# A change to a kernel

A Trainium2 kernel in Tile. Each change is traced through the code before it is run; then its result is given, and at the end why.

## The inputs

From the reference program:

~~~python
D_MODEL = 1024
BATCH = 1
SEQ = 512
DEPTH = 2
CHUNK = 64
Q_BLOCK = 128
MEM_LEN = 256
N_MIXERS = 2
ROPE_THETA = 500000.0
LN_EPS = 1e-5
DEEPNORM_ALPHA = (2.0 * DEPTH) ** 0.25
DEEPNORM_BETA = (8.0 * DEPTH) ** -0.25
DIFF_HEADS = 8
DIFF_HEAD_DIM = 64
DIFF_ROPE_DIM = DIFF_HEAD_DIM // 4
MLA_HEADS = 8
MLA_Q_RANK = 256
MLA_KV_RANK = 256
MLA_ROPE_DIM = 32
MLA_NOPE_DIM = 96
MLA_V_DIM = 128
IDX_HEADS = 16
IDX_DIM = 64
IDX_ROPE_DIM = IDX_DIM // 4
IDX_TOPK_MAX = 256
MEM_HEADS = 4
MEM_HEAD_DIM = D_MODEL // MEM_HEADS
N_GROUPS = 4
EXPERTS_PER_GROUP = 4
N_EXPERTS = N_GROUPS * EXPERTS_PER_GROUP
EXPERT_TOP_K = 2
EXPERT_FF = 512
N_DIFF_LAYERS = (DEPTH + 1) // 2
N_DSA_LAYERS = DEPTH // 2
kernel_name = "hybrid_diff_dsa_hmoe_deepnorm_encoder"
~~~

The reference program's inputs, by name, type and shape:

~~~text
x: float32 [1, 512, 1024]
mem: float32 [1, 256, 1024]
positions: int32 [1, 512]
a_w_in: float32 [1, 1024, 3072]
a_lambda: float32 [1, 4, 64]
a_subln_g: float32 [1, 128]
a_w_out: float32 [1, 1024, 1024]
b_w_in: float32 [1, 1024, 624]
b_q_norm_g: float32 [1, 256]
b_kv_norm_g: float32 [1, 256]
b_w_uq: float32 [1, 256, 1024]
b_w_qidx: float32 [1, 256, 1024]
b_w_uk: float32 [1, 8, 256, 96]
b_w_uv: float32 [1, 8, 256, 128]
b_w_out: float32 [1, 1024, 1024]
mem_w_kv: float32 [1024, 2048]
xa_w_q: float32 [2, 1024, 1024]
xa_w_out: float32 [2, 1024, 1024]
moe_w_group: float32 [2, 1024, 4]
moe_b_group: float32 [2, 4]
moe_w_expert: float32 [2, 1024, 16]
moe_b_expert: float32 [2, 16]
moe_w_gate: float32 [2, 16, 1024, 512]
moe_w_up: float32 [2, 16, 1024, 512]
moe_w_down: float32 [2, 16, 512, 1024]
ln_g: float32 [2, 3, 1024]
ln_b: float32 [2, 3, 1024]
~~~

## The kernel

This version passes the check below. Parts that the changes do not touch are left out, as marked.

~~~python
import math
import re
from contextlib import ExitStack
import numpy as np
import concourse.bass as bass
import concourse.tile as tile
from concourse import mybir
from concourse._compat import with_exitstack
from concourse.masks import make_identity
F32 = mybir.dt.float32
F32R = mybir.dt.float32r
F16 = mybir.dt.float16
BF16 = mybir.dt.bfloat16
I32 = mybir.dt.int32
AF = mybir.ActivationFunctionType
ALU = mybir.AluOpType
AX = mybir.AxisListType
ENG = mybir.EngineType
P = 128
D = 1024
KD = D // P
S = 512
NT = S // P
MEM = 256
FF = 512
NE = 16
CHUNK = 64
EPS = 1e-5
ALPHA = (2.0 * 2) ** 0.25
NEG = -1.0e30
TOPK = 128
CAP = 128
NONE = 600
BIG = 4096.0
NX = 6
S0 = 2
DBL = (5, 11)
HP = 400
FILL = [["q2"], ["v1", "q3"], ["q4"], ["v2", "q5"], ["m0", "q6"], ["v3", "q7"], ["m1", "m2"], ["m3"]]
NFIRST = 3
NSEC = 4
SCH = 1
PREST = 2
EX = 9
DSA0 = ("P0", "P1", "F0 P2", "F1 P3")
DSA = ("F2 q0 F3 q1 s0 s1 q2 s2 q3 s3 u0 u1 u2 u3 "
       "k0 k1 k2 k3 k4 k5 k6 k7 v0 v1 v2 v3 x1 a0 x2 a1 x3 a2 a3")
LNS = 768
TG = 2
TLNS = 1024
TMAN = {mybir.EngineType.DVE}
SCT = 4
RTB = 12
WB = 6
RB = 3
MDEP = 6
TWO_PI = 2.0 * math.pi
C1 = 6.28125
C2 = float(np.float32(np.round((TWO_PI - C1) * 2.0 ** 19) / 2.0 ** 19))
C3 = float(np.float32(TWO_PI - C1 - C2))
RMAGIC = 1.5 * 2.0 ** 23
PI_IN = 3.1415925
IF_ENG = [ENG.PE, ENG.DVE, ENG.Activation, ENG.Pool, ENG.SP]
@with_exitstack
def encoder(ctx: ExitStack, tc: tile.TileContext, I, out, taps=None):
    nc = tc.nc
    taps = taps or {}
    const = ctx.enter_context(tc.tile_pool(name="const", bufs=1))
    sb = ctx.enter_context(tc.tile_pool(name="sb", bufs=2))
    ps = ctx.enter_context(tc.tile_pool(name="ps", bufs=2, space=bass.MemoryType.PSUM))
    dr = ctx.enter_context(tc.tile_pool(name="dr", bufs=1, space=bass.MemoryType.DRAM))
    def mm(name):
        return ps.tile([P, 512], F32, tag="mm", name=name, bufs=2)
    def tp(name):
        return ps.tile([P, 512], F32, tag="tp", name=name, bufs=2)
    def sc2(name):
        return ps.tile([P, 1024], F32, tag="sc", name=name, bufs=2)
    BUFS = dict(a=3, b=2, c=2, d=2, e=2, f=2, g=2)
    def t4(tag, name, shape=None, dtype=F32):
        return sb.tile(shape or [P, 1024], dtype, tag=tag, name=name, bufs=BUFS[tag])
    def t2(tag, name, shape=None, dtype=F32):
        return sb.tile(shape or [P, 512], dtype, tag=tag, name=name, bufs=BUFS[tag])
    def act8(name, shape, dtype=F32R):
        return sb.tile(shape, dtype, tag="act", name=name, bufs=8)
    def w8(name, shape, dtype=F32R):
        return sb.tile(shape, dtype, tag="W", name=name, bufs=WB)
    def r8(name, shape):
        return sb.tile(shape, F32, tag="R", name=name, bufs=RB)
    class Tall:
        def __init__(self, name, dtype=F32R):
            self.t = [act8(f"{name}{q}", [P, 4, S], dtype) for q in range(2)]
        def __call__(self, k, c=slice(0, S)):
            return self.t[k // 4][:, k % 4, c]
    def small(name, shape, dtype=F32, bufs=2):
        return sb.tile(shape, dtype, tag="_" + re.sub(r"\d+", "", name), name=name, bufs=bufs)
    def tap(name, t_ap):
        if name in taps:
            nc.sync.dma_start(taps[name], t_ap)
    ctx.enter_context(tc.manual_schedule(engines={ENG.SP, ENG.Pool}))
    ident = const.tile([P, P], F32, name="ident")
    make_identity(nc, ident)
    junk = const.tile([P, 1024], BF16, name="junk")
    iota = sb.tile([P, P], F32, tag="e", name="iotaw", bufs=BUFS["e"])
    nc.gpsimd.iota(iota, pattern=[[1, P]], base=0, channel_multiplier=0, allow_small_or_imprecise_dtypes=True)
    iota16 = const.tile([P, P], F16, name="iota16")
    nc.vector.tensor_copy(iota16, iota)
    pidx = const.tile([P, 1], F32, name="pidx")
    nc.gpsimd.iota(pidx, pattern=[[0, 1]], base=0, channel_multiplier=1, allow_small_or_imprecise_dtypes=True)
    tokf = const.tile([P, NT], F32, name="tokf")
    for t in range(NT):
        nc.vector.tensor_scalar(tokf[:, t:t + 1], pidx, float(t * P - NONE), None, op0=ALU.add)
    iotab = const.tile([P, P], F32, name="iotab")
    nc.vector.tensor_scalar(iotab, iota, BIG, None, op0=ALU.add)
    tri = const.tile([P, P], BF16, name="tri")
    nc.vector.tensor_scalar(tri, iota, pidx, None, op0=ALU.is_gt)
    iota_w = iota
    iota = const.tile([P, NE], F32, name="iota")
    nc.vector.tensor_copy(iota, iota_w[:, 0:NE])
    tie = const.tile([P, 4, 4], F32, name="tie")
# ... lines 120 to 122 left out
    ones_b = const.tile([P, P], BF16, name="ones_b")
    nc.vector.memset(ones_b, 1.0)
    mrow = const.tile([1, P], BF16, name="mrow")
    nc.vector.memset(mrow[:, 0:CHUNK], NEG)
    nc.vector.memset(mrow[:, CHUNK:P], 0.0)
    mcol = const.tile([1, P], BF16, name="mcol")
    nc.vector.memset(mcol[:, 0:CHUNK], 0.0)
    nc.vector.memset(mcol[:, CHUNK:P], 1.0)
    posi = const.tile([P, NT], I32, name="posi")
    nc.gpsimd.dma_start(posi, I["positions"].rearrange("o (t p) -> p (o t)", p=P))
    CS = const.tile([P, NT, 32], F32, name="CS")
    SN = const.tile([P, NT, 32], F32, name="SN")
    CSD = const.tile([P, NT, 16], F32, name="CSD")
    SND = const.tile([P, NT, 16], F32, name="SND")
    def rope_tables():
        fr = const.tile([P, 16], F32, name="fr")
# ... lines 139 to 141 left out
        posf = const.tile([P, NT], F32, name="posf")
# ... lines 143 to 162 left out
        nc.vector.tensor_copy(SND, SN.rearrange("p t (n s) -> p t n s", s=2)[:, :, :, 0])
    def rsqrt(x, n, name, mul, add):
        v = small("rsv" + name, [P, n])
        y = small("rsy" + name, [P, n])
# ... lines 167 to 170 left out
        nc.vector.tensor_scalar(yi, v.bitcast(I32), 1, None, op0=ALU.logical_shift_right)
# ... lines 172 to 179 left out
        return y
    def wsplit(raw, hi, lo, scale=None, chunks=1, eng=nc.vector):
        if scale is None:
            n = raw.shape[1] // chunks
            for c in (slice(j * n, j * n + n) for j in range(chunks)):
                nc.scalar.activation(hi[:, c], raw[:, c], AF.Copy)
                eng.tensor_tensor(lo[:, c], raw[:, c], hi[:, c].bitcast(F32), op=ALU.subtract)
        else:
            for k in range(raw.shape[1]):
                nc.scalar.activation(hi[:, k], raw[:, k], AF.Copy, scale=scale(k))
                nc.vector.scalar_tensor_tensor(lo[:, k], raw[:, k], scale(k), hi[:, k].bitcast(F32),
                                               op0=ALU.mult, op1=ALU.subtract)
        return hi, lo
    class Stream:
        def __init__(self):
            self.units, self.raw, self.n = [], {}, 0
        def add(self, name, src, shape=(P, 8, 256), scale=None, alloc=w8, depth=RB):
            loads = src if callable(src) else (lambda raw: [(raw, src)])
            self.units.append((name, loads, list(shape), scale, alloc, depth))
        def ahead(self, depth, q=nc.sync):
            for m in range(self.n, min(self.n + depth, len(self.units))):
                if m not in self.raw:
                    nm, loads, shape, _, alloc, _ = self.units[m]
                    self.raw[m] = r8(f"{nm}r", shape)
                    for sl, src in loads(self.raw[m]):
                        q.dma_start(sl, src)
        def get(self, name, chunks=1, eng=nc.vector):
            n = self.n
            nm, _, shape, scale, alloc, depth = self.units[n]
            assert nm == name, (nm, name)
            self.ahead(1)
            W = wsplit(self.raw[n], alloc(name + "h", shape), alloc(name + "l", shape), scale, chunks, eng)
            self.n += 1
            self.ahead(depth)
            return W
    U = Stream()
    def ts(t):
        return slice(t * P, (t + 1) * P)
    def mm3(o, terms):
        n = len(terms)
        for i, (lh, ll, rh, rl) in enumerate(terms):
            nc.tensor.matmul(o, lh, rh, start=i == 0, stop=False)
            nc.tensor.matmul(o, lh, rl, start=False, stop=False)
            nc.tensor.matmul(o, ll, rh, start=False, stop=i == n - 1)
    def split_evac(hi, lo, src):
        nc.scalar.activation(hi, src, AF.Copy)
        nc.vector.tensor_sub(lo, src, hi.bitcast(F32))
    def to_T(src, hT, t, name, halves=False):
        if halves:
            pts = [mm(f"{name}{q}") for q in range(2)]
# ... lines 230 to 243 left out
    def rope(dst, src, cs, sn, n, half, name):
        c = cs.unsqueeze(1).to_broadcast([P, n, 2 * half])
        t1 = small("rpa", [P, n, 2 * half], bufs=1)
        t2 = small("rpb", [P, n, 2 * half], bufs=1)
        nc.vector.tensor_tensor(t1, src, c, op=ALU.mult)
        nc.vector.tensor_tensor(t2[:, :, 0:half], src[:, :, half:],
                                sn[:, 0:half].unsqueeze(1).to_broadcast([P, n, half]), op=ALU.mult)
        nc.vector.tensor_tensor(t2[:, :, half:], src[:, :, 0:half],
                                sn[:, half:].unsqueeze(1).to_broadcast([P, n, half]), op=ALU.mult)
        nc.vector.tensor_tensor(dst, t1, t2, op=ALU.add)
    gb_cache = {}
    def load_gb(i, j, q=nc.gpsimd):
        g = t4("a", f"g{i}{j}")
        q.dma_start(g, I["ln_g"][i, j].partition_broadcast(P))
        b = t4("a", f"b{i}{j}")
        q.dma_start(b, I["ln_b"][i, j].partition_broadcast(P))
        return g, b
    last_sq = [None]
    def ln_stats(hx, sums, name, eps=EPS):
        nmu = small(name + "m", [P, 1])
        if len(sums) == 2:
            nc.vector.tensor_scalar(nmu, sums[0], sums[1], -1.0 / D, op0=ALU.add, op1=ALU.mult)
        else:
            nc.vector.tensor_scalar(nmu, sums[0], -1.0 / D, None, op0=ALU.mult)
        ss = small(name + "s", [P, 1])
        last_sq[0] = nc.scalar.activation(junk, hx, AF.Square, bias=nmu, accum_out=ss)
        return nmu, rsqrt(ss, 1, name, 1.0 / D, eps)
    def ln_scale(hx, nmu, gb):
        nc.vector.scalar_tensor_tensor(hx, hx, nmu, gb[0], op0=ALU.add, op1=ALU.mult)
    last_shift = [None]
    def ln_shift(hx, rstd, gb, n=LNS):
        c = slice(0, n)
        last = nc.vector.scalar_tensor_tensor(hx[:, c], hx[:, c], rstd, gb[1][:, c], op0=ALU.mult, op1=ALU.add)
        if n < D:
            c = slice(n, D)
            nc.gpsimd.tensor_scalar(hx[:, c], hx[:, c], rstd, None, op0=ALU.mult)
            nc.gpsimd.tensor_tensor(hx[:, c], hx[:, c], gb[1][:, c], op=ALU.add)
        last_shift[0] = last
    def wq4(ap, q):
        return ap[:, q * 256:(q + 1) * 256].rearrange("(k p) n -> p k n", p=P)
    def out_proj(oT, src, ij, name, after, R=None, pre=None):
# ... lines 285 to 287 left out
        for hf in range(2):
            W = [U.get(f"{name}w{hf}{q}") for q in range(2)]
            for t in range(NT):
# ... lines 291 to 300 left out
                if hf == 1:
# ... lines 302 to 307 left out
                    if pre:
                        pre(t)
    def reload(src, name, tags="abcd", q=nc.gpsimd, t0=0):
        hx = []
        for t, tag in enumerate(tags, t0):
            x = t4(tag, f"{name}{t}")
            q.dma_start(x, src[ts(t), :])
            hx.append(x)
        return hx
    def diff_attention(x_ap):
        w_in = I["a_w_in"][0]
        hT = (Tall("xTh"), Tall("xTl"))
# ... lines 320 to 335 left out
        nlam = const.tile([P, 1], F32, name="nlam")
# ... lines 337 to 343 left out
        def qk_proj(h):
            W = U.get(f"wqk{h}") if h else W0
# ... lines 346 to 378 left out
        def v_proj(g):
            W = U.get(f"wv{g}")
            vs[g] = t4("b", f"V{g}", [P, NT, 256])
            for th in range(2):
                pv = mm(f"pv{g}{th}")
                for u in range(2):
                    c = ts(2 * th + u)
                    mm3(pv[:, u * 256:(u + 1) * 256],
                        [(hT[0](k, c), hT[1](k, c), W[0][:, k, :], W[1][:, k, :]) for k in range(8)])
                nc.any.tensor_copy(vs[g][:, 2 * th:2 * th + 2, :], pv.rearrange("p (u n) -> p u n", u=2))
        def attend(h):
            V = vs[h // 2][:, :, ts(h % 2)]
            Q, K = qkT[h][:, 0], qkT[h][:, 1]
# ... lines 392 to 444 left out
    mk_d = dr.tile([4, P, 2, MEM], F32, name="mk_d")
    mv_d = dr.tile([4, P, 2, MEM], F32, name="mv_d")
    memT = []
    def mem_T():
        mh = w8("memTh", [P, 8, MEM])
        ml = w8("memTl", [P, 8, MEM])
        for u in range(2):
            mt = t4("d", f"mem{u}")
            nc.sync.dma_start(mt, I["mem"][0, u * P:(u + 1) * P, :])
            pt = sc2(f"mT{u}")
            for k in range(8):
                nc.tensor.transpose(pt[:, k * P:(k + 1) * P], mt[:, k * P:(k + 1) * P], ident)
            v = pt.rearrange("p (k n) -> p k n", k=8)
            split_evac(mh[:, :, ts(u)], ml[:, :, ts(u)], v)
        memT.extend([mh, ml])
    def mem_kv(h):
# ... lines 461 to 463 left out
        W = U.get(f"mwk{h}")
# ... lines 465 to 472 left out
        W = U.get(f"mwv{h}")
# ... lines 474 to 481 left out
    def mem_attention(i, hT):
        oT = (Tall(f"xoTh{i}"), Tall(f"xoTl{i}"))
        Qs = {}
        def q_proj(h):
            nm = f"{i}{h}"
            W = U.get(f"xwq{nm}")
            Q = Qs[h] = t4("a", f"xQ{nm}", [P, 2, S])
            o = [mm(f"xq{nm}{dt}") for dt in range(2)]
            for hf in range(2):
                c = slice(hf * 256, hf * 256 + 256)
                for dt in range(2):
                    mm3(o[dt][:, c], [(W[0][:, k, ts(dt)], W[1][:, k, ts(dt)], hT[0](k, c), hT[1](k, c))
                                      for k in range(8)])
            for dt in range(2):
                nc.any.tensor_copy(Q[:, dt, :], o[dt])
        def attend(h):
            nm = f"{i}{h}"
            Q = Qs[h]
# ... lines 500 to 538 left out
    h_d = dr.tile([S, D], F32, name="h_d")
    acc_d = dr.tile([S, D], F32, name="acc_d")
# ... lines 541 to 562 left out
        return dict(w=wg, c=rc, lg=small(f"lgs{i}", [P, NT, 20]), lp=None, rank=small(f"rk{i}", [P, NT, 20]),
                    gsel=small(f"rg{i}", [P, NT, 4]), sel=small(f"rs{i}", [P, NT, NE], BF16))
    def router_part(R, t, hf, x, nm):
        pt = tp(f"hTf{nm}")
        for j in range(4):
            nc.tensor.transpose(pt[:, ts(j)], x[:, ts(j)], ident)
        xT = t2("e", f"hTs{nm}")
# ... lines 570 to 593 left out
        nc.vector.scalar_tensor_tensor(R["sel"][:, t].rearrange("p (a b) -> p a b", a=4),
                                       rank[:, 4:20].rearrange("p (a b) -> p a b", a=4), 1.5,
                                       gsel.unsqueeze(2).to_broadcast([P, 4, 4]), op0=ALU.is_lt, op1=ALU.mult)
    def router(i, R):
        lg = R["lg"]
        V = nc.vector
        n_ = [0]
        def T(shape, dtype=F32):
            n_[0] += 1
            if shape[1:] == [NT, NE] and dtype == F32:
                return sb.tile(shape, dtype, tag="rt", name=f"rt{i}_{n_[0]}", bufs=RTB)
            return sb.tile(shape, dtype, tag=f"rt{n_[0]}", name=f"rt{i}_{n_[0]}", bufs=1)
        def bc(x, n):
            return x.unsqueeze(2).to_broadcast([P, NT, n])
# ... lines 608 to 615 left out
        pos0 = T([P, NT, S0])
# ... lines 617 to 627 left out
        val, prm = T([P, NE]), T([P, NE])
# ... lines 629 to 631 left out
        who = []
# ... lines 633 to 661 left out
        for oh in (oh1, oh2):
# ... lines 663 to 669 left out
        gate = T([P, NT])
        V.tensor_reduce(gate, gd, axis=AX.X, op=ALU.add)
# ... lines 672 to 675 left out
        cv = [T([P, NT, 3]), T([P, NT, 3])]
# ... lines 677 to 681 left out
        for k, oh in enumerate((oh1, oh2)):
# ... lines 683 to 695 left out
        xe, xb = T([P, NE]), T([P, NE])
# ... lines 697 to 721 left out
        V.tensor_scalar(xbl, xbl, float(CAP), float(CAP), op0=ALU.mult, op1=ALU.add)
        yield dict(n=nxi, e=xs, ei=xsi, b=xbl)
    def expert_units(i, e):
        def w(nm):
            a = I["moe_w_" + nm][i]
            return a[e] if isinstance(e, int) else a[bass.ds(e, 1)].rearrange("o a b -> (o a) b")
        us = []
        for q in range(2):
            for nm in ("gate", "up"):
                us.append((w(nm)[:, q * 256:(q + 1) * 256].rearrange("(k p) f -> p k f", p=P), [P, 8, 256]))
        for q in range(2):
            us.append((w("down")[q * 256:(q + 1) * 256, :].rearrange("(k p) f -> p k f", p=P), [P, 2, 1024]))
        return us
    last_ix = [None]
    def slot_tokens(pos, nm):
        o = tp(f"pi{nm}")
        for t in range(NT):
            oh = sb.tile([P, P], F32, tag="ohf", name=f"oh{nm}{t}", bufs=2)
            nc.vector.tensor_scalar(oh, iotab, pos[:, t:t + 1], None, op0=ALU.is_equal)
            nc.tensor.matmul(o[:, 0:1], oh, tokf[:, t:t + 1], start=t == 0, stop=t == NT - 1)
        idx = small(f"ix{nm}", [P, 1], I32)
        last_ix[0] = nc.vector.tensor_scalar(idx, o[:, 0:1], float(NONE), None, op0=ALU.add)
        return idx
    def slots(who, cv, e, base, nm, dt=I32):
        pw = small(f"pw{nm}", [P, NT, 3], bufs=2)
        pv = small(f"pv{nm}", [P, NT, 3], bufs=2)
        for k, o in enumerate((pw, pv)):
            nc.vector.scalar_tensor_tensor(o, who[k].unsqueeze(2).to_broadcast([P, NT, 3]), e, cv[k],
                                           op0=ALU.is_equal, op1=ALU.mult)
        nc.vector.tensor_tensor(pw, pw, pv, op=ALU.add)
        o = tp(f"pi{nm}")
        for t in range(NT):
            oh = sb.tile([P, P], F32, tag="ohf", name=f"oh{nm}{t}", bufs=2)
            if base is None:
                nc.vector.tensor_scalar(oh, iotab, pw[:, t, 0:1], None, op0=ALU.is_equal)
            else:
                nc.vector.tensor_scalar(oh, iotab, base, pw[:, t, 0:1], op0=ALU.add, op1=ALU.is_equal)
            nc.tensor.matmul(o[:, 0:2], oh, pw[:, t, 1:3], start=t == 0, stop=t == NT - 1)
        sw = small(f"sw{nm}", [P, 1], bufs=4)
        nc.vector.tensor_copy(sw, o[:, 0:1])
        idx = small(f"sx{nm}", [P, 1], I32, bufs=4)
        nc.vector.tensor_scalar(idx, o[:, 1:2], float(NONE), None, op0=ALU.add)
        return idx, sw, pw
    def gather_begin(nm):
        x = t4("a", f"xg{nm}")
        nc.gpsimd.memset(x, 0.0)
        return x
    def gather(idx, x):
        nc.gpsimd.indirect_dma_start(out=x, out_offset=None, in_=h_d[:, :],
                                     in_offset=bass.IndirectOffsetOnAxis(ap=idx[:, 0:1], axis=0),
                                     bounds_check=S - 1, oob_is_err=False)
    def gathered_T(x, nm, both=None):
        if both is None:
            xh = t4("b", f"xh{nm}", [P, 8, P], F32R)
            xl = t4("c", f"xl{nm}", [P, 8, P], F32R)
        else:
            xh, xl = both
        pt = sc2(f"xgT{nm}")
        for k in range(8):
            nc.tensor.transpose(pt[:, ts(k)], x[:, ts(k)], ident)
        split_evac(xh, xl, pt.rearrange("p (k n) -> p k n", k=8))
        return xh, xl
    def ff_half(q, xT, W, nm):
        xh, xl = xT
        pg = mm(f"pg{nm}{q}")
        pu = mm(f"pu{nm}{q}")
        for j, o in enumerate((pg, pu)):
            U = W(2 * q + j)
            mm3(o[:, 0:256], [(xh[:, k, :], xl[:, k, :], U[0][:, k, :], U[1][:, k, :]) for k in range(8)])
        hid = t2("f", f"hid{nm}{q}", [P, 256])
        with tc.high_priority(offset=HP):
            nc.scalar.activation(hid, pg[:, 0:256], AF.Silu)
            nc.vector.tensor_tensor(hid, hid, pu[:, 0:256], op=ALU.mult)
        return hid
    def hid_T(q, hid, nm):
        pt = tp(f"hT{nm}{q}")
        for f in range(2):
            nc.tensor.transpose(pt[:, ts(f)], hid[:, ts(f)], ident)
        hs = t2("e", f"hs{nm}{q}", [P, 2, 256], F32R)
        with tc.high_priority(offset=HP):
            split_evac(hs[:, 0], hs[:, 1], pt[:, 0:256])
        return hs
    def put_back(y, py, ix, sw):
        nc.scalar.activation(y[:, 0:512], py[:, 0:512], AF.Copy, scale=sw)
        nc.vector.tensor_scalar(y[:, 512:1024], py[:, 512:1024], sw, None, op0=ALU.mult)
        nc.gpsimd.indirect_dma_start(out=acc_d[:, :], out_offset=bass.IndirectOffsetOnAxis(ap=ix[:, 0:1], axis=0),
                                     in_=y, in_offset=None, bounds_check=S - 1, oob_is_err=False,
                                     compute_op=ALU.add)
    def ff_down(hT, W, ix, sw, nm):
        py = sc2(f"py{nm}")
        D_ = [W(4), W(5)]
        for n in range(2):
            c = slice(n * 512, (n + 1) * 512)
            mm3(py[:, c], [(hT[f // 2][:, 0, ts(f % 2)], hT[f // 2][:, 1, ts(f % 2)],
                            D_[f // 2][0][:, f % 2, c], D_[f // 2][1][:, f % 2, c]) for f in range(4)])
        put_back(t4("d", f"y{nm}"), py, ix, sw)
    def down_part(q, py, hs, Dq, halves=(0, 1)):
        for f in range(2):
            for n in halves:
                c = slice(n * 512, (n + 1) * 512)
                for k, (a, b) in enumerate(((0, 0), (0, 1), (1, 0))):
                    nc.tensor.matmul(py[:, c], hs[:, a, ts(f)], Dq[b][:, f, c], start=q == f == k == 0,
                                     stop=q == f == 1 and k == 2)
    PERM, XU = {}, {}
    def moe(i, R, before, after, first):
        rt = router(i, R)
        xg, xT = {}, {}
        blocks = {p: ([p, NE + DBL.index(p)] if p in DBL else [p]) for p in range(NE)}
        for v in range(2):
            xg[v] = gather_begin(f"{i}_{v}")
        pos0 = next(rt)
        SX = {}
        def place(v):
            p = v if v < NE else DBL[v - NE]
            SX[v] = slots(who, cv, prm[:, p:p + 1], None if v < NE else float(CAP), f"{i}_{v}")
        def fetch(p):
            for v in blocks.get(p, []):
                if v not in xg:
                    xg[v] = gather_begin(f"{i}_{v}")
                if v < S0:
                    ix = slot_tokens(pos0[:, :, v], f"{i}_{v}")
                else:
                    place(v)
                    ix = SX[v][0]
                gather(ix, xg[v])
        def turn(p):
            for v in blocks.get(p, []):
                xT[v] = gathered_T(xg.pop(v), f"{i}_{v}")
        def block(j):
            nm = f"{i}_x{j}"
            ix, sw, _ = slots(who, cv, xtra["e"][:, j:j + 1], xtra["b"][:, j:j + 1], nm)
            nc.gpsimd.memset(XG, 0.0)
            gather(ix, XG)
            gathered_T(XG, nm, XT)
            ev = nc.values_load(xtra["ei"][0:1, j:j + 1], engines=[ENG.SP], min_val=0, max_val=NE - 1)
            us = expert_units(i, ev)
            unit = {}
            def W(q):
                if q not in unit:
                    src, shape = us[q]
                    view = [t.rearrange("p (a b) -> p a b", a=shape[1]) for t in [XR[q % 2]] + X[q % 3]]
                    nc.sync.dma_start(view[0], src)
                    wsplit(*view)
                    unit[q] = view[1:]
                return unit[q]
            h0 = ff_half(0, XT, W, nm)
            h1 = ff_half(1, XT, W, nm)
            ff_down([hid_T(0, h0, nm), hid_T(1, h1, nm)], W, ix, sw, nm)
        def extra(j):
            with tc.If(nx > j):
                block(j)
                if j + 1 < NX:
                    extra(j + 1)
        def last_select():
            sel = t2("g", f"bsel{i}", [P, S], F32R)
            ix = small(f"lx{i}", [P, 1])
            nc.vector.tensor_copy(ix, SX[NE - 1][0])
            for t in range(NT):
                nc.vector.tensor_scalar(sel[:, ts(t)], iota16, float(t * P), ix, op0=ALU.add, op1=ALU.is_equal)
            return sel, SX[NE - 1][2]
        fetch(0)
        ix0 = last_ix[0].ins
        with tc.issue_after(ix0):
            for j in range(len(first), NSEC):
                first.append(U.get(f"mw{i}_0_{j}", SCH))
            fetch(1)
        turn(0)
        for p in range(NE):
            bl = blocks[p]
            nm = [f"{i}_{v}" for v in bl]
            unit = {}
            def W(j):
                if j not in unit:
                    if p == 0 and j < len(first):
                        unit[j] = first[j]
                    elif p < S0:
                        with tc.issue_after(ix0):
                            unit[j] = U.get(f"mw{i}_{p}_{j}")
                    else:
                        unit[j] = U.get(f"mw{i}_{p}_{j}")
                return unit[j]
            h = [ff_half(0, xT[v], W, n) for v, n in zip(bl, nm)]
            if p == 0:
                prm, PERM[i] = next(rt)
                who, cv = next(rt)
                for v in range(S0):
                    place(v)
            if p == PREST:
                xtra = next(rt)
            fetch(p + 2)
            if p + 3 == NE:
                sel, wsel = last_select()
            if len(bl) == 1:
                h1 = ff_half(1, xT.pop(p), W, nm[0])
                hT = [hid_T(0, h[0], nm[0])]
                turn(p + 1)
                hT.append(hid_T(1, h1, nm[0]))
                if p + 1 < NE:
                    ff_down(hT, W, *SX[p][:2], nm[0])
            else:
                h1, hT = [], []
                for k, v in enumerate(bl):
                    hT.append(hid_T(0, h[k], nm[k]))
                    h1.append(ff_half(1, xT.pop(v), W, nm[k]))
                    if k == 0:
                        turn(p + 1)
                py = [sc2(f"py{n}") for n in nm]
                for k in range(2):
                    down_part(0, py[k], hT[k], W(4))
                    hT[k] = hid_T(1, h1[k], nm[k])
                for k, v in enumerate(bl):
                    down_part(1, py[k], hT[k], W(5))
                    put_back(t4("d", f"y{nm[k]}"), py[k], *SX[v][:2])
            if p == EX:
                XR = [act8(f"XR{i}{q}", [P, 2048], F32) for q in range(2)]
                X = [[(act8, w8)[k](f"X{i}{q}{k}", [P, 2048]) for k in range(2)] for q in range(3)]
                XG = gather_begin(f"{i}_x")
                XT = (t4("b", f"Xh{i}", [P, 8, P], F32R), t4("c", f"Xl{i}", [P, 8, P], F32R))
                nx = nc.values_load(xtra["n"][0:1, 0:1], engines=IF_ENG, min_val=0, max_val=NX)
                extra(0)
        nm = nm[0]
        W(4), W(5)
        hx = reload(acc_d, f"mhx{i}", "aaab")
        gb = (t4("c", f"mg{i}"), t4("b", f"mb{i}"))
        nc.sync.dma_start(gb[0], I["ln_g"][i, 2].partition_broadcast(P))
        if i == 0:
            U.ahead(RB)
        nc.sync.dma_start(gb[1], I["ln_b"][i, 2].partition_broadcast(P))
        py = sc2(f"py{nm}")
        yh, yl = (t4("d", f"by{v}{i}", [P, D], F32R) for v in "hl")
        down_part(0, py, hT[0], W(4))
        for n in range(2):
            c = slice(n * 512, (n + 1) * 512)
            down_part(1, py, hT[1], W(5), (n,))
            with tc.high_priority(offset=HP):
                split_evac(yh[:, c], yl[:, c], py[:, c])
        before()
        sums, nmu, ss = (small(f"m{v}{i}", [P, NT]) for v in "snq")
        def add(t):
            pc = sc2(f"pc{nm}{t}")
            for n in range(2):
                c = slice(n * 512, (n + 1) * 512)
                nc.tensor.matmul(pc[:, c], sel[:, ts(t)], yh[:, c], start=True, stop=False)
                nc.tensor.matmul(pc[:, c], sel[:, ts(t)], yl[:, c], start=False, stop=True)
            nc.vector.scalar_tensor_tensor(hx[t], pc, wsel[:, t, 1:2], hx[t], op0=ALU.mult, op1=ALU.add,
                                           accum_out=sums[:, t:t + 1])
            nc.vector.tensor_scalar(nmu[:, t:t + 1], sums[:, t:t + 1], -1.0 / D, None, op0=ALU.mult)
            nc.scalar.activation(junk, hx[t], AF.Square, bias=nmu[:, t:t + 1], accum_out=ss[:, t:t + 1])
# ... lines 970 to 983 left out
    def dsa(hT, W3):
# ... lines 985 to 989 left out
        widx = const.tile([P, NT, 16], F32, name="widx")
        pbs = {}
        def compress_mm(t):
            c = ts(t)
            pb = pbs[t] = sc2(f"bp{t}")
            p1, p2 = pb[:, 0:512], pb[:, 512:624]
            for j, W in enumerate(W3[0:2]):
                mm3(p1[:, j * 256:(j + 1) * 256],
                    [(hT[0](k, c), hT[1](k, c), W[0][:, k, :], W[1][:, k, :]) for k in range(8)])
            mm3(p2, [(hT[0](k, c), hT[1](k, c), W3[2][0][:, k, :], W3[2][1][:, k, :]) for k in range(8)])
# ... lines 1000 to 1054 left out
        def qi(t):
            if "qi" not in W2:
                with tc.issue_after(last_shift[0].ins):
                    W2["qi"] = U.get("bwqi")
            qproj(W2["qi"], t, 16, 8, CSD, SND, qiT, "qi")
        def uq(t):
            if "uq" not in W2:
                W2["uq"] = U.get("bwuq")
            qproj(W2["uq"], t, 8, 16, CS, SN, qT, "uq")
# ... lines 1064 to 1092 left out
        def uk(h):
            if "uk" not in W2:
                W2["uk"] = U.get("bwuk")
            Wuk = W2["uk"]
            o = mm(f"bk{h}")
            nc.tensor.matmul(o, emb, krT, start=True, stop=False)
            for k in range(2):
                for a, b in ((0, 0), (0, 1), (1, 0)):
                    nc.tensor.matmul(o, Wuk[a][:, k, h, :], cT[b][:, 2 + k, :], start=False,
                                     stop=k == 1 and a == 1)
            nc.scalar.activation(kT(h), o, AF.Copy)
        V = []
# ... lines 1105 to 1119 left out
        def topk(t):
            m = masks[t]
            for r in range(TOPK // 8):
                m8 = small(f"m8{t}{r}", [P, 8], bufs=4)
                nc.vector.max(m8, m)
                nc.vector.match_replace(out=m, in_to_replace=m8, in_values=m, imm_value=3.0e8 * NEG)
            nc.vector.tensor_scalar(m, m, 3.0e8 * NEG, NEG, op0=ALU.not_equal, op1=ALU.mult)
# ... lines 1127 to 1170 left out
        def run(order):
            for st in order.split():
                steps[st[0]](int(st[1:]))
        return run, oT
    gsub = const.tile([P, 1], F32, name="gsub")
    gq = const.tile([P, 2], F32, name="gq")
    gkv = const.tile([P, 2], F32, name="gkv")
    def plan():
        def k256(ap, c):
            return ap[:, c:c + 256].rearrange("(k p) n -> p k n", p=P)
        def k2(ap):
            return ap.rearrange("(k p) n -> p k n", p=P)
        w_in = I["a_w_in"][0]
        def qk(h):
            def loads(raw):
                return [(raw[:, :, ts(j)],
                         w_in[:, j * D + h * P:j * D + (h + 1) * P].rearrange("(k p) n -> p k n", p=P))
                        for j in range(2)]
            U.add(f"wqk{h}", loads)
        def v(g):
            U.add(f"wv{g}", k256(w_in, 2 * D + g * 256))
        def m(h):
            U.add(f"mwk{h}", k256(I["mem_w_kv"], h * 256))
            U.add(f"mwv{h}", k256(I["mem_w_kv"], D + h * 256))
        for f in ["q0", "v0", "q1"] + sum(FILL, []):
            dict(q=qk, v=v, m=m)[f[0]](int(f[1]))
        def proj(name, ap, scale=None):
            for hf in range(2):
                for q in range(2):
                    U.add(f"{name}w{hf}{q}", k256(ap, hf * 512 + q * 256), scale=scale)
        def bq(k):
            return gq[:, k:k + 1]
        def bkv(k):
            return gkv[:, k:k + 1]
        def heads(ap, w):
            def loads(raw):
                if w < P:
                    nc.gpsimd.memset(raw[:, :, :, 0:P - w], 0.0)
                return [(raw[:, k, :, P - w:], ap[:, ts(k), :].rearrange("h p n -> p h n")) for k in range(2)]
            return loads
# ... lines 1211 to 1229 left out
                def loads(raw, i=i, p=p, j=j):
                    if (i, p) not in XU:
                        e = p
                        if p >= S0:
                            e = nc.values_load(PERM[i][0:1, p:p + 1], engines=[ENG.SP], min_val=0, max_val=NE - 1)
                        XU[i, p] = expert_units(i, e)
                    return [(raw, XU[i, p][j][0])]
# ... lines 1237 to 1243 left out
    h2_d = dr.tile([S, D], F32, name="h2_d")
    oT = diff_attention(x_ap)
    nl = 2
    for i in range(nl):
        hT = (Tall(f"hTh{i}"), Tall(f"hTl{i}"))
        def after0(t, h):
            tap(f"ln{i}0_{t}", h)
            nc.gpsimd.dma_start(h_d[ts(t), :], h)
            to_T(h, hT, t, f"hT{i}{t}")
# ... lines 1253 to 1257 left out
        R = router_begin(i)
        def after1(t, h):
            tap(f"ln{i}1_{t}", h)
            nc.gpsimd.dma_start(h_d[ts(t), :], h)
            nc.sync.dma_start(acc_d[ts(t), :], h)
        first = []
        def pre(t):
            if t < NFIRST:
                first.append(U.get(f"mw{i}_0_{t}"))
        out_proj(oT, h_d, (i, 1), f"xp{i}", after1, R, pre)
        gT, W3, D3 = [], [], []
        def before():
            if i + 1 < nl:
                gT.extend([Tall("gTh"), Tall("gTl")])
                W3.extend(U.get(n, SCT) for n in ("bwq", "bwkv"))
                D3.extend(dsa(gT, W3))
        def after2(t, h):
            tap(f"ln{i}2_{t}", h)
            if i + 1 == nl:
                nc.sync.dma_start(out[0, ts(t), :], h)
            else:
                nc.sync.dma_start(h2_d[ts(t), :], h)
                to_T(h, gT, t, f"gT{i}{t}", True)
                if t == 0:
                    W3.append(U.get("bwr", SCT))
                D3[0](DSA0[t])
# ... lines 1284 to 1287 left out
_INS = ["x", "mem", "positions", "a_w_in", "a_lambda", "a_subln_g", "a_w_out",
# ... lines 1289 to 1292 left out
_OUTS = [((1, 512, 1024), "float32")]
def kernel(**inputs):
# ... lines 1295 to 1298 left out
    for name in _INS:
        a = np.ascontiguousarray(inputs[name])
        arrays[f"in_{name}_dram"] = a
        aps[name] = nc.dram_tensor(f"in_{name}_dram", a.shape, mybir.dt.from_np(a.dtype), kind="ExternalInput").ap()
    outs = [nc.dram_tensor(f"out_{i}_dram", shape, mybir.dt.from_np(np.dtype(d)), kind="ExternalOutput").ap()
# ... lines 1304 to 1309 left out
~~~

## The check

Each version is built for the chip and then run in the instruction-level simulator with its race detector on. The run must end, and the outputs must be finite and agree with the reference within bounds. A version can fail by a data race, a semaphore race, a deadlock, NaN or inf, wrong values, a read of memory that it has not written, or a refusal by the build. The simulator fills memory that was never written with NaN and refuses most reads of bytes that still belong to an earlier tile. Tile gives a tile its slot at its first write; tiles of one tag take their slots in the order in which the code first writes them, while other ready work may be reordered; a deadlock over slots is found when the kernel is built. The race detector takes semaphore waits and drains, with what follows from them, as order. Queue order serves between TensorE's matmuls and transposes, except in the row-tile case below; on another engine it does not order a compute instruction's write after an earlier compute instruction's read, whatever the distance. It also counts as data races, when nothing orders them, two engines on one PSUM bank and 32-partition quadrant, reads included; two matmuls from different row tiles of one tiling mode into one bank and quadrant; and two Pool instructions in which different Q7 cores both read or both write the same 16 partitions, the cores being counted from each operand's start partition. A wait on an engine's compute instruction covers its earlier compute instructions. Most reads of SBUF or PSUM bytes last written under another tensor's name are refused, padding included.

## Change 1, to the kernel above

~~~diff
--- before.py
+++ after.py
@@ -50,7 +50,13 @@
 TLNS = 1024
 TMAN = {mybir.EngineType.DVE}
 SCT = 4
+SCM = 1
+POOLU = ()
+YACT = 0
 RTB = 12
+OHB = 4
+LA = 3
+MAN = {mybir.EngineType.PE, mybir.EngineType.DVE, mybir.EngineType.Activation}
 WB = 6
 RB = 3
 MDEP = 6
@@ -736,32 +742,39 @@
     def slot_tokens(pos, nm):
         o = tp(f"pi{nm}")
         for t in range(NT):
-            oh = sb.tile([P, P], F32, tag="ohf", name=f"oh{nm}{t}", bufs=2)
+            oh = sb.tile([P, P], F32, tag="ohf", name=f"oh{nm}{t}", bufs=OHB)
             nc.vector.tensor_scalar(oh, iotab, pos[:, t:t + 1], None, op0=ALU.is_equal)
             nc.tensor.matmul(o[:, 0:1], oh, tokf[:, t:t + 1], start=t == 0, stop=t == NT - 1)
         idx = small(f"ix{nm}", [P, 1], I32)
         last_ix[0] = nc.vector.tensor_scalar(idx, o[:, 0:1], float(NONE), None, op0=ALU.add)
         return idx
-    def slots(who, cv, e, base, nm, dt=I32):
-        pw = small(f"pw{nm}", [P, NT, 3], bufs=2)
+    def slots_begin(who, cv, e, base, nm):
+        pw = small(f"pw{nm}", [P, NT, 3], bufs=3)
         pv = small(f"pv{nm}", [P, NT, 3], bufs=2)
         for k, o in enumerate((pw, pv)):
             nc.vector.scalar_tensor_tensor(o, who[k].unsqueeze(2).to_broadcast([P, NT, 3]), e, cv[k],
                                            op0=ALU.is_equal, op1=ALU.mult)
         nc.vector.tensor_tensor(pw, pw, pv, op=ALU.add)
-        o = tp(f"pi{nm}")
+        ohs = []
         for t in range(NT):
-            oh = sb.tile([P, P], F32, tag="ohf", name=f"oh{nm}{t}", bufs=2)
+            oh = sb.tile([P, P], F32, tag="ohf", name=f"oh{nm}{t}", bufs=OHB)
             if base is None:
                 nc.vector.tensor_scalar(oh, iotab, pw[:, t, 0:1], None, op0=ALU.is_equal)
             else:
                 nc.vector.tensor_scalar(oh, iotab, base, pw[:, t, 0:1], op0=ALU.add, op1=ALU.is_equal)
-            nc.tensor.matmul(o[:, 0:2], oh, pw[:, t, 1:3], start=t == 0, stop=t == NT - 1)
-        sw = small(f"sw{nm}", [P, 1], bufs=4)
+            ohs.append(oh)
+        return ohs, pw
+    def slots_end(ohs, pw, nm):
+        o = tp(f"pi{nm}")
+        for t in range(NT):
+            nc.tensor.matmul(o[:, 0:2], ohs[t], pw[:, t, 1:3], start=t == 0, stop=t == NT - 1)
+        sw = small(f"sw{nm}", [P, 1], bufs=6)
         nc.vector.tensor_copy(sw, o[:, 0:1])
-        idx = small(f"sx{nm}", [P, 1], I32, bufs=4)
+        idx = small(f"sx{nm}", [P, 1], I32, bufs=6)
         nc.vector.tensor_scalar(idx, o[:, 1:2], float(NONE), None, op0=ALU.add)
         return idx, sw, pw
+    def slots(who, cv, e, base, nm):
+        return slots_end(*slots_begin(who, cv, e, base, nm), nm)
     def gather_begin(nm):
         x = t4("a", f"xg{nm}")
         nc.gpsimd.memset(x, 0.0)
@@ -781,29 +794,34 @@
             nc.tensor.transpose(pt[:, ts(k)], x[:, ts(k)], ident)
         split_evac(xh, xl, pt.rearrange("p (k n) -> p k n", k=8))
         return xh, xl
+    def up(x, Wu, nm):
+        o = mm(nm)
+        mm3(o[:, 0:256], [(x[0][:, k, :], x[1][:, k, :], Wu[0][:, k, :], Wu[1][:, k, :]) for k in range(8)])
+        return o
+    def gate(pg, nm):
+        hid = t2("f", f"hid{nm}", [P, 256])
+        nc.scalar.activation(hid, pg[:, 0:256], AF.Silu)
+        return hid
     def ff_half(q, xT, W, nm):
-        xh, xl = xT
-        pg = mm(f"pg{nm}{q}")
-        pu = mm(f"pu{nm}{q}")
-        for j, o in enumerate((pg, pu)):
-            U = W(2 * q + j)
-            mm3(o[:, 0:256], [(xh[:, k, :], xl[:, k, :], U[0][:, k, :], U[1][:, k, :]) for k in range(8)])
-        hid = t2("f", f"hid{nm}{q}", [P, 256])
-        with tc.high_priority(offset=HP):
-            nc.scalar.activation(hid, pg[:, 0:256], AF.Silu)
-            nc.vector.tensor_tensor(hid, hid, pu[:, 0:256], op=ALU.mult)
+        pg, pu = up(xT, W(2 * q), f"pg{nm}{q}"), up(xT, W(2 * q + 1), f"pu{nm}{q}")
+        hid = gate(pg, f"{nm}{q}")
+        nc.vector.tensor_tensor(hid, hid, pu[:, 0:256], op=ALU.mult)
         return hid
-    def hid_T(q, hid, nm):
-        pt = tp(f"hT{nm}{q}")
+    def hid_T(hid, nm):
+        pt = tp(f"hT{nm}")
         for f in range(2):
             nc.tensor.transpose(pt[:, ts(f)], hid[:, ts(f)], ident)
-        hs = t2("e", f"hs{nm}{q}", [P, 2, 256], F32R)
-        with tc.high_priority(offset=HP):
-            split_evac(hs[:, 0], hs[:, 1], pt[:, 0:256])
+        hs = t2("e", f"hs{nm}", [P, 2, 256], F32R)
+        split_evac(hs[:, 0], hs[:, 1], pt[:, 0:256])
         return hs
-    def put_back(y, py, ix, sw):
-        nc.scalar.activation(y[:, 0:512], py[:, 0:512], AF.Copy, scale=sw)
-        nc.vector.tensor_scalar(y[:, 512:1024], py[:, 512:1024], sw, None, op0=ALU.mult)
+    def scale_rows(y, py, sw):
+        for n in range(2):
+            c = slice(n * 512, (n + 1) * 512)
+            if n == 0 or YACT:
+                nc.scalar.activation(y[:, c], py[:, c], AF.Copy, scale=sw)
+            else:
+                nc.vector.tensor_scalar(y[:, c], py[:, c], sw, None, op0=ALU.mult)
+    def scatter(y, ix):
         nc.gpsimd.indirect_dma_start(out=acc_d[:, :], out_offset=bass.IndirectOffsetOnAxis(ap=ix[:, 0:1], axis=0),
                                      in_=y, in_offset=None, bounds_check=S - 1, oob_is_err=False,
                                      compute_op=ALU.add)
@@ -814,7 +832,9 @@
             c = slice(n * 512, (n + 1) * 512)
             mm3(py[:, c], [(hT[f // 2][:, 0, ts(f % 2)], hT[f // 2][:, 1, ts(f % 2)],
                             D_[f // 2][0][:, f % 2, c], D_[f // 2][1][:, f % 2, c]) for f in range(4)])
-        put_back(t4("d", f"y{nm}"), py, ix, sw)
+        y = t4("d", f"y{nm}")
+        scale_rows(y, py, sw)
+        scatter(y, ix)
     def down_part(q, py, hs, Dq, halves=(0, 1)):
         for f in range(2):
             for n in halves:
@@ -831,22 +851,11 @@
             xg[v] = gather_begin(f"{i}_{v}")
         pos0 = next(rt)
         SX = {}
-        def place(v):
+        def place_begin(v):
             p = v if v < NE else DBL[v - NE]
-            SX[v] = slots(who, cv, prm[:, p:p + 1], None if v < NE else float(CAP), f"{i}_{v}")
-        def fetch(p):
-            for v in blocks.get(p, []):
-                if v not in xg:
-                    xg[v] = gather_begin(f"{i}_{v}")
-                if v < S0:
-                    ix = slot_tokens(pos0[:, :, v], f"{i}_{v}")
-                else:
-                    place(v)
-                    ix = SX[v][0]
-                gather(ix, xg[v])
-        def turn(p):
-            for v in blocks.get(p, []):
-                xT[v] = gathered_T(xg.pop(v), f"{i}_{v}")
+            return slots_begin(who, cv, prm[:, p:p + 1], None if v < NE else float(CAP), f"{i}_{v}")
+        def turn(v):
+            xT[v] = gathered_T(xg.pop(v), f"{i}_{v}")
         def block(j):
             nm = f"{i}_x{j}"
             ix, sw, _ = slots(who, cv, xtra["e"][:, j:j + 1], xtra["b"][:, j:j + 1], nm)
@@ -866,7 +875,7 @@
                 return unit[q]
             h0 = ff_half(0, XT, W, nm)
             h1 = ff_half(1, XT, W, nm)
-            ff_down([hid_T(0, h0, nm), hid_T(1, h1, nm)], W, ix, sw, nm)
+            ff_down([hid_T(h0, f"{nm}0"), hid_T(h1, f"{nm}1")], W, ix, sw, nm)
         def extra(j):
             with tc.If(nx > j):
                 block(j)
@@ -879,68 +888,135 @@
             for t in range(NT):
                 nc.vector.tensor_scalar(sel[:, ts(t)], iota16, float(t * P), ix, op0=ALU.add, op1=ALU.is_equal)
             return sel, SX[NE - 1][2]
-        fetch(0)
-        ix0 = last_ix[0].ins
+        for v in range(S0):
+            gather(slot_tokens(pos0[:, :, v], f"{i}_{v}"), xg[v])
+            if v == 0:
+                ix0 = last_ix[0].ins
+                with tc.issue_after(ix0):
+                    for j in range(len(first), NSEC):
+                        first.append(U.get(f"mw{i}_0_{j}", SCH))
         with tc.issue_after(ix0):
-            for j in range(len(first), NSEC):
-                first.append(U.get(f"mw{i}_0_{j}", SCH))
-            fetch(1)
+            prm, PERM[i] = next(rt)
+            who, cv = next(rt)
+            for v in range(S0):
+                SX[v] = slots_end(*place_begin(v), f"{i}_{v}")
         turn(0)
-        for p in range(NE):
+        unit = dict(enumerate(first))
+        def ahead(n):
+            for m in range(len(unit), min(n, 6 * NE - 1) + 1):
+                unit[m] = U.get(f"mw{i}_{m // 6}_{m % 6}", SCM, nc.gpsimd if m % 6 in POOLU and m >= 12 else nc.vector)
+        done = []
+        def position(p, la):
             bl = blocks[p]
             nm = [f"{i}_{v}" for v in bl]
-            unit = {}
+            nxt = blocks.get(p + 1, [])
+            far = blocks.get(p + 2, [])
+            n0 = 6 * p
+            q = [None] * 4
+            def look(k):
+                if k < len(far):
+                    q[k] = place_begin(far[k])
+            def fetch(k):
+                if k < len(far):
+                    v = far[k]
+                    xg[v] = gather_begin(f"{i}_{v}")
+                    SX[v] = slots_end(*q[k], f"{i}_{v}")
+                    gather(SX[v][0], xg[v])
+            def mul(h, pu):
+                nc.vector.tensor_tensor(h, h, pu[:, 0:256], op=ALU.mult)
             def W(j):
-                if j not in unit:
-                    if p == 0 and j < len(first):
-                        unit[j] = first[j]
-                    elif p < S0:
-                        with tc.issue_after(ix0):
-                            unit[j] = U.get(f"mw{i}_{p}_{j}")
-                    else:
-                        unit[j] = U.get(f"mw{i}_{p}_{j}")
-                return unit[j]
-            h = [ff_half(0, xT[v], W, n) for v, n in zip(bl, nm)]
-            if p == 0:
-                prm, PERM[i] = next(rt)
-                who, cv = next(rt)
-                for v in range(S0):
-                    place(v)
-            if p == PREST:
-                xtra = next(rt)
-            fetch(p + 2)
-            if p + 3 == NE:
-                sel, wsel = last_select()
+                return unit[n0 + j]
+            x = xT.pop(bl[0])
+            ahead(n0 + la)
+            pg = up(x, W(0), f"pg{nm[0]}0")
+            ahead(n0 + 1 + la)
+            for f in done:
+                f()
+            done.clear()
+            pu = up(x, W(1), f"pu{nm[0]}0")
+            h = [gate(pg, f"{nm[0]}0")]
             if len(bl) == 1:
-                h1 = ff_half(1, xT.pop(p), W, nm[0])
-                hT = [hid_T(0, h[0], nm[0])]
-                turn(p + 1)
-                hT.append(hid_T(1, h1, nm[0]))
-                if p + 1 < NE:
-                    ff_down(hT, W, *SX[p][:2], nm[0])
+                mul(h[0], pu)
+                look(0)
+                ahead(n0 + 2 + la)
+                pg = up(x, W(2), f"pg{nm[0]}1")
+                fetch(0)
+                hT = [hid_T(h[0], f"{nm[0]}0")]
+                ahead(n0 + 3 + la)
+                pu = up(x, W(3), f"pu{nm[0]}1")
+                h1 = gate(pg, f"{nm[0]}1")
+                mul(h1, pu)
+                look(1)
+                ahead(n0 + 4 + la)
+                if p + 1 == NE:
+                    hT.append(h1)
+                    return hT, nm
+                py = sc2(f"py{nm[0]}")
+                down_part(0, py, hT[0], W(4))
+                fetch(1)
+                hT.append(hid_T(h1, f"{nm[0]}1"))
+                turn(nxt[0])
+                ahead(n0 + 5 + la)
+                down_part(1, py, hT[1], W(5))
+                pys = [py]
             else:
-                h1, hT = [], []
-                for k, v in enumerate(bl):
-                    hT.append(hid_T(0, h[k], nm[k]))
-                    h1.append(ff_half(1, xT.pop(v), W, nm[k]))
-                    if k == 0:
-                        turn(p + 1)
-                py = [sc2(f"py{n}") for n in nm]
+                xb = xT.pop(bl[1])
+                pgb = up(xb, W(0), f"pg{nm[1]}0")
+                mul(h[0], pu)
+                pub = up(xb, W(1), f"pu{nm[1]}0")
+                h.append(gate(pgb, f"{nm[1]}0"))
+                mul(h[1], pub)
+                look(0)
+                ahead(n0 + 2 + la)
+                pg = up(x, W(2), f"pg{nm[0]}1")
+                fetch(0)
+                hT = [hid_T(h[0], f"{nm[0]}0")]
+                ahead(n0 + 3 + la)
+                pu = up(x, W(3), f"pu{nm[0]}1")
+                h1 = [gate(pg, f"{nm[0]}1")]
+                pgb = up(xb, W(2), f"pg{nm[1]}1")
+                mul(h1[0], pu)
+                hT.append(hid_T(h[1], f"{nm[1]}0"))
+                pub = up(xb, W(3), f"pu{nm[1]}1")
+                h1.append(gate(pgb, f"{nm[1]}1"))
+                mul(h1[1], pub)
+                turn(nxt[0])
+                ahead(n0 + 4 + la)
+                pys = [sc2(f"py{n}") for n in nm]
                 for k in range(2):
-                    down_part(0, py[k], hT[k], W(4))
-                    hT[k] = hid_T(1, h1[k], nm[k])
-                for k, v in enumerate(bl):
-                    down_part(1, py[k], hT[k], W(5))
-                    put_back(t4("d", f"y{nm[k]}"), py[k], *SX[v][:2])
-            if p == EX:
-                XR = [act8(f"XR{i}{q}", [P, 2048], F32) for q in range(2)]
-                X = [[(act8, w8)[k](f"X{i}{q}{k}", [P, 2048]) for k in range(2)] for q in range(3)]
-                XG = gather_begin(f"{i}_x")
-                XT = (t4("b", f"Xh{i}", [P, 8, P], F32R), t4("c", f"Xl{i}", [P, 8, P], F32R))
-                nx = nc.values_load(xtra["n"][0:1, 0:1], engines=IF_ENG, min_val=0, max_val=NX)
-                extra(0)
+                    down_part(0, pys[k], hT[k], W(4))
+                    hT[k] = hid_T(h1[k], f"{nm[k]}1")
+                ahead(n0 + 5 + la)
+                for k in range(2):
+                    down_part(1, pys[k], hT[k], W(5))
+            for k, v in enumerate(bl):
+                y = t4("d", f"y{nm[k]}")
+                scale_rows(y, pys[k], SX[v][1])
+                done.append(lambda y=y, v=v: scatter(y, SX[v][0]))
+            if len(nxt) > 1:
+                turn(nxt[1])
+        def part(a, b):
+            with tc.manual_schedule(engines=MAN):
+                for p in range(a, b):
+                    r = position(p, max(min(LA, 6 * b - 1 - 6 * p), 0) if b == EX + 1 else LA)
+                for f in done:
+                    f()
+                done.clear()
+            return r
+        part(0, EX + 1)
+        xtra = next(rt)
+        XR = [act8(f"XR{i}{q}", [P, 2048], F32) for q in range(2)]
+        X = [[(act8, w8)[k](f"X{i}{q}{k}", [P, 2048]) for k in range(2)] for q in range(3)]
+        XG = gather_begin(f"{i}_x")
+        XT = (t4("b", f"Xh{i}", [P, 8, P], F32R), t4("c", f"Xl{i}", [P, 8, P], F32R))
+        nx = nc.values_load(xtra["n"][0:1, 0:1], engines=IF_ENG, min_val=0, max_val=NX)
+        extra(0)
+        hT, nm = part(EX + 1, NE)
+        sel, wsel = last_select()
+        def W(j):
+            return unit[6 * NE - 6 + j]
         nm = nm[0]
-        W(4), W(5)
+        ahead(6 * NE)
         hx = reload(acc_d, f"mhx{i}", "aaab")
         gb = (t4("c", f"mg{i}"), t4("b", f"mb{i}"))
         nc.sync.dma_start(gb[0], I["ln_g"][i, 2].partition_broadcast(P))
@@ -950,6 +1026,7 @@
         py = sc2(f"py{nm}")
         yh, yl = (t4("d", f"by{v}{i}", [P, D], F32R) for v in "hl")
         down_part(0, py, hT[0], W(4))
+        hT[1] = hid_T(hT[1], f"{nm}1")
         for n in range(2):
             c = slice(n * 512, (n + 1) * 512)
             down_part(1, py, hT[1], W(5), (n,))
~~~

### Trace

1. Hunks in order.
- Constants: `SCM=1`, `POOLU=()`, `YACT=0`, `OHB=4`, `LA=3`, `MAN`={PE, DVE, ACT}.
- `slot_tokens`, `slots`: tag `ohf` 2→4; split into `slots_begin`/`slots_end`; `pw` bufs 3, `sw`/`sx` bufs 6; tag `tp`.
- `up`, `gate`, `ff_half`, `hid_T`: tags `mm`, `f`, `tp`, `e`; `high_priority` dropped.
- `put_back` becomes `scale_rows` and `scatter`; tag `d`, `acc_d`.
- `moe`: `place`/`fetch` replaced; `position`, `ahead` (tag `W`, 6 slots; `R`, 3), `part` under `manual_schedule(MAN)`; `xtra`, X tiles and `last_select` moved; tags `act`, `a`, `b`, `c`, `sc`.
- Tail: `ahead(6*NE)`, and `hid_T(hT[1])` after `down_part(0, ...)`.

2. Tag `W` demand. `U.get` allocates `alloc(name + "h")` and `alloc(name + "l")`, default `alloc=w8`, `WB = 6`. The `U.add` lines for the `mw` units are left out (within lines 1237 to 1243), so their `alloc` is not printed. One constraint follows from the passing code: at `p == EX` it takes three `act8` and three `w8` tiles for X and two `act8` for XR, with no weight unit held past W(5) of position 9. Two readings exist: both halves in `W` (3 units live at most), or part of them in `act` (8 slots, hTs dead during `moe`). `NSEC = 4` units are fetched into `first` before `turn(0)` in the old code; under free scheduling the fourth could wait for unit 0's readers, so this does not decide the reading.

3. Lookahead in program order. In `position(p, la)` with la=3: `ahead(n0 + la)` splits units up to n0+3 before `up(x, W(0))`. With PE, DVE and ACT in program order, unit n0+3's split needs a slot. With all halves in `W`, units n0..n0+2 hold six slots; unit n0+3 needs unit n0's release, which needs `up(x, W(0))` on PE. At p=1: position 0 ended with `ahead(5+3)`, placed before `down_part(1, py, hT[1], W(5))`, so unit 8 is requested while units 5, 6, 7 are still held. Unit 8's ACT copy waits for unit 5's readers on PE. Those matmuls need `hT[1]`, whose `split_evac` stands earlier on ACT and DVE. PE does not need unit 8 yet, so PE proceeds and frees the slot. A stall, not a cycle.

4. The same test through a single position. `ahead(n0+1+la)` asks for unit n0+4; its slot is that of n0+1, read by `pu = up(x, W(1))`, which follows in program order. PE needs x and unit n0+1 only, both produced earlier, and an `mm` slot: `pg` holds one, the other was held by the previous `pu`, already read by `mul`. Free. `gate` on ACT comes after the split and runs once PE finishes `pu`. `ahead(n0+2+la)` asks n0+5, slot of n0+2, read by `up(x, W(2))`; its `mm` slot is that of `pg`, freed by the earlier `gate`. `ahead(n0+3+la)` waits on `up(x, W(3))`; its `mm` slot is freed by the earlier `mul`; PE before it runs `slots_end` matmuls and `hid_T` transposes whose inputs and `tp` readers are earlier. `ahead(n0+4+la)` waits on `down_part(0, W(4))`; `hT[0]` is earlier; `sc` holds the previous `py` and `xgT`, both with earlier readers. Single positions close under either reading.

5. Double position p=5, n0=30, all halves in `W`. Units 30, 31, 32 are split by position 4. `ahead(33)` at the top needs the slot of unit 30. Unit 30's readers: `pg = up(x, W(0))` and `pgb = up(xb, W(0))`. PE order is `pg`, `pu = up(x, W(1))`, `pgb`. `pgb` needs an `mm` slot (bufs=2): `pg` and `pu` hold both. `pg` is released by `gate(pg)` on ACT, which stands after unit 33's `nc.scalar.activation(hi..., AF.Copy)` in ACT program order. That copy waits for unit 30's release, which waits for `pgb`. A cycle under this reading: ACT copy(33) → `pgb` → `gate(pg)` → ACT copy(33).

6. The other reading, with six units of room (hi in `act`, lo in `W`, as X is built with `(act8, w8)[k]`). Unit 33 replaces 27, unit 34 replaces 28, both read in position 4. `ahead(35)` replaces 29, `ahead(36)` replaces 30 after `pgb`; `ahead(37)` replaces 31; `ahead(38)` replaces 32. No cycle. Evidence from the passing code: X takes one `act8` and one `w8` per unit and XR two `act8`. `pre(t)` fetches `NFIRST = 3` units inside `out_proj` while its own units `W[...]` of `hf == 1` (two units, four `w8` halves) still have readers; with six `W` slots only one further all-`W` unit fits, yet free scheduling could defer the others. Neither fact decides; `Stream.add` carries an `alloc` parameter called once per half with the same function, so one unit sits wholly in `act` or wholly in `W`. Alternating units would give 3+4 units of room. That lambda or choice is unprinted.

7. Tags independent of step 2. Tag `b`/`c` (bufs 2), xT tiles. At p=4: x=xT4; `turn(5)` writes xT5 while xT4's readers are earlier; `turn(nxt[1])` writes xT16 into xT4's slot. At p=5: `turn(6)` follows the last `up(xb, W(3))`; xT5 released. At p=9: `turn(10)` leaves xT10 live; `XT` takes the other slot. At p=10, after the `If`: `turn(11)` takes XT's slot, `turn(17)` xT10's. Closed.

8. Tag `a` (bufs 3). p=3: xg4 live; `fetch(0)` xg5; `fetch(1)` xg16 makes three; `turn(4)` frees one. p=4: xg5, xg16, xg6: three. p=9: xg10 live, `fetch(0)` xg11, `fetch(1)` xg17, `turn(10)` frees xg10; `XG` makes three with xg11 and xg17. p=10: xg12 takes XG's slot. Fits exactly. The memset is on Pool, in program order; its slot's reader is an earlier PE transpose.

9. X tiles at the boundary. la in part 0 is `min(3, 59 - 6p)`: at p=9, `min(3, 5) = 3`. So position 9 runs `ahead(54+5+3)`, and units 60, 61, 62 are split before the `If` and read only after it. X then needs three `w8` and five `act8` slots at once, all used inside the `If`, a discrete unit. Free after unit 59: `W` 6 and `act` 8, less units 60..62 (six halves). All in `W`: zero free, three needed, deadlock. Two units in `W`, one in `act`: `W` has 2 free, three needed, deadlock. One in `W`, two in `act`: `act` has 4 free, five needed, deadlock. All in `act`: 2 free, deadlock. Only a 3+3 split of halves fits (`W` 3 free, `act` 5 free), reachable by an `alloc` that picks by the name's last letter; that line is unprinted. Correction to step 6: such a function could split a unit. The exact fit 3+3=6 and 3+5=8 is notable, but the old code held no units there, and the clamp on la shows an intent to stop at unit 59 that it fails to reach.

10. Remaining places. `ohf`: `look` writes four tiles, `fetch` reads them before the next `look`. `mm`, `f`, `e` in the double branch: hid0, hid0b live; `hid_T(h[0])` precedes `gate` for h1[0]; `hid_T(h[1])` precedes the second. `e`: `hT[k]` rewritten after `down_part(0)` reads. `d`: deferred scatters run before the next position's y. `sw` bufs 6 covers positions p..p+2, at most five tiles. `pw` of block 15 is last and survives for `wsel`. Tail: `hT[0]` and the new `hid_T` use two `e` slots.

11. Weighing. With the printed default `alloc=w8`, step 5 gives a slot cycle at position 5 and step 9 a second one at the `If`; step 9 also fails for every whole-unit allocation. Only a split of halves by name escapes both. The forecast is a deadlock over slots, found at build time.

Verdict before the run: it deadlocks (chance of passing: 17 in 100).

### Result

The version deadlocked.

~~~text
DeadlockException: Deadlock detected!
Tile XR00_8123 (needed by I-8149, BassTileConditionalBlock from kernel.py::880) is waiting for a slot of tag 'act' of pool 'sb' (bufs=8); only 4 of that tag's slots are held (by mw0_10_0h_7960, mw0_10_0l_7961, mw0_10_2h_8059, mw0_10_2l_8060), but this control-flow block can't start until as many are free as its body uses.
If the tiles on a line above must be live at the same time, raise bufs= for their tag or give some of them another tag.
  line 1382, in kernel: with tile.TileContext(nc, schedule_with_timeline_sim=True) as tc:
~~~

## Trying a fix

Step 9 found it, in its case of two units in `act`: the four held tiles are both halves of units 60 and 62, so `XR00` and the other four lack one slot. The stop belongs in `ahead`, after the offset is added.

~~~diff
--- before.py
+++ after.py
@@ -903,6 +903,7 @@
         turn(0)
         unit = dict(enumerate(first))
+        stop = [6 * NE - 1]
         def ahead(n):
-            for m in range(len(unit), min(n, 6 * NE - 1) + 1):
+            for m in range(len(unit), min(n, stop[0]) + 1):
                 unit[m] = U.get(f"mw{i}_{m // 6}_{m % 6}", SCM, nc.gpsimd if m % 6 in POOLU and m >= 12 else nc.vector)
         done = []
@@ -997,7 +998,8 @@
                 turn(nxt[1])
         def part(a, b):
+            stop[0] = 6 * b - 1
             with tc.manual_schedule(engines=MAN):
                 for p in range(a, b):
-                    r = position(p, max(min(LA, 6 * b - 1 - 6 * p), 0) if b == EX + 1 else LA)
+                    r = position(p, LA)
                 for f in done:
                     f()
~~~

The first part now stops at unit 59, so no split weight is held at the `If`: `act` offers 8 slots for five tiles and `W` 6 for three. Position 10 then splits units 60 to 63 after X is released, and the second part still reaches unit 95. The units seen alternate between the tags, which likely removes the cycle of step 5. A later deadlock or race, in the second part or the tail, could still have been hidden. Chance of passing: 77 in 100.

The patched version passed the check.

The run confirms that stopping `ahead` at unit 59 before the `If` cures the slot deadlock, and that no second fault was hidden behind it; the patched version was not run on a chip. The patch gives up splitting units 60 to 62 ahead of the block. The calls of `ahead` in `position` could be clamped instead. The forecast's alternation rests on left-out lines: 61 is only absent from the holders of `act`.

## Why change 1 failed

The rule comes from the message: for tiles first written inside it, as those of X and XR are here, the conditional block starts only when as many slots of a tag are free as its body uses. A tile that is held across the block, and whose reads cannot be reordered ahead of it, can never free its slot in time. In the passing kernel `W(j)` fetched a unit on demand within its own position, so no split unit of position 10 existed at `p == EX`.

On a chip. The build stops while the instructions are being ordered, so no program exists and nothing reaches a chip.

The trace in hindsight. Step 9 decided it, and the message bears out its case of one unit in `W` and two in `act`. The split by halves is ruled out, since whole units sit in `act`. Step 6's remark that a unit sits wholly in one tag agrees with this, so step 9's correction to it did not apply.

Step 11 ranked step 5's cycle first; it rested on the unprinted `alloc`, taken as all `w8`. The patched version keeps those lines at la=3 and builds without such a cycle. Steps 3 and 5 assign slots as if every unit sat in `W`, a premise that the message refutes. Step 5's count holds: position 4 ends with `ahead(24+5+3)` = 32.

Step 10's bound of five `sw` tiles also holds: positions p..p+2 have at most four blocks, and the extra blocks use another tag, `_sw_x`.

To carry over. When a prefetch runs ahead of a `tc.If` block, compute the highest unit index requested before the block, offsets included, and count per tag the slots held across it against the tiles its body uses.
